# A change to a kernel

A Trainium2 kernel in Tile. Each change is traced through the code before it is run; then its result is given, and at the end why.

## The inputs

From the reference program:

~~~python
D_MODEL = 1024
BATCH = 1
SEQ = 512
DEPTH = 2
ATT_HEADS = 8
ATT_KV_HEADS = 2
HEAD_DIM = 64
IDX_HEADS = 8
IDX_DIM = 64
TOPK_MAX = 256
Q_BLOCK = 128
ROPE_THETA = 10000.0
RWKV_HEADS = 4
RWKV_HEAD = 64
RWKV_DECAY_LORA = 32
RWKV_A_LORA = 32
RWKV_MV_LORA = 32
RWKV_GATE_LORA = 64
RWKV_GN_EPS = 64e-5
GDN_HEADS = 4
GDN_HEAD = 64
GDN_CONV = 4
GDN_CHUNK = 64
D_FF = 2816
NORM_EPS = 1e-6
ATT_W = ATT_HEADS * HEAD_DIM
KV_W = ATT_KV_HEADS * HEAD_DIM
RWKV_W = RWKV_HEADS * RWKV_HEAD
GDN_W = GDN_HEADS * GDN_HEAD
MIX_W = ATT_W + RWKV_W + GDN_W
ATT_SPLITS = (ATT_W, KV_W, KV_W, IDX_HEADS * IDX_DIM, IDX_DIM, IDX_HEADS)
RWKV_SPLITS = (RWKV_W, RWKV_W, RWKV_W, RWKV_DECAY_LORA, RWKV_A_LORA, RWKV_GATE_LORA)
GDN_SPLITS = (GDN_W, GDN_W, GDN_W, GDN_W, GDN_HEADS, GDN_HEADS)
RWKV_IN = sum(RWKV_SPLITS)
GROUP_SPLITS = (sum(ATT_SPLITS), RWKV_IN, sum(GDN_SPLITS))
IN_W = sum(GROUP_SPLITS)
GRID_W = 64
CTX_LEN = 256
N_EVEN = (DEPTH + 1) // 2
N_ODD = DEPTH // 2
def setup_inputs(seed=0):
    out = dict(first_inputs(seed))
    for name, value in second_inputs(seed + 1).items():
        if name != "x":
            out[name + "_2"] = value
    return out
def setup_inputs(seed=0):
    import zlib
    import numpy as np
    out = dict(_drawn_inputs(seed))
    spreads = {}
    factors = {'att_q_norm': 8.0,
     'att_k_norm': 8.0,
     'rwkv_a0': 3.08,
     'rwkv_gn_w': 5.625,
     'rwkv_gn_b': 5.206,
     'rwkv_v0': 8.0,
     'rwkv_v_down': 7.233,
     'rwkv_v_up': 7.099,
     'gdn_o_norm': 4.679,
     'ctx_2': 6.401,
     'ada_b_2': 2.751,
     'norm1_g_2': 2.783,
     'norm2_g_2': 4.311,
     'q_norm_g_2': 8.0,
     'kv_norm_g_2': 8.0,
     'q_gain_2': 8.0,
     'k_gain_2': 8.0}
    for name, (base, spread) in spreads.items():
        noise = np.random.default_rng([zlib.crc32(name.encode()), seed]).standard_normal(out[name].shape)
        drawn = base * np.exp(spread * noise) if base else spread * noise
        out[name] = __import__('jax').numpy.asarray(drawn.astype(out[name].dtype))
    for name, factor in factors.items():
        out[name] = (out[name] * factor).astype(out[name].dtype)
    return out
~~~

## The kernel

This version passes the check below. Parts that the changes do not touch are left out, as marked.

~~~python
from contextlib import ExitStack, contextmanager
import math
import numpy as np
import concourse.bass as bass
import concourse.tile as tile
from concourse import mybir
from concourse._compat import with_exitstack
F32 = mybir.dt.float32
F32R = mybir.dt.float32r
I32 = mybir.dt.int32
BF16 = mybir.dt.bfloat16
AF = mybir.ActivationFunctionType
ALU = mybir.AluOpType
AX = mybir.AxisListType
D = 1024
T = 512
F = 2816
KD = D // 128
NF = F // 128
SL = 1024
EPS = 1e-6
# ... lines 22 to 28 stand in the diff
    same = (i[:, None] // 64) == (i[None, :] // 64)
    le = (i[:, None] <= i[None, :])
# ... lines 31 to 33 left out
    pos = np.arange(T, dtype=f)
# ... lines 35 to 62 left out
_PO = {}
# ... lines 64 to 78 left out
class Net:
    def __init__(self, ctx, tc, cst):
        self.ctx, self.tc, self.nc = ctx, tc, tc.nc
        nc = self.nc
        self.xp = ctx.enter_context(tc.tile_pool(name="xp", bufs=1))
        self.sm = ctx.enter_context(tc.tile_pool(name="sm", bufs=2))
        self.fp = ctx.enter_context(tc.tile_pool(name="fp", bufs=1))
        self.wraw = ctx.enter_context(tc.tile_pool(name="wraw", bufs=3))
        self.whi = ctx.enter_context(tc.tile_pool(name="whi", bufs=2))
        self.wlo = ctx.enter_context(tc.tile_pool(name="wlo", bufs=2))
        self.ps = ctx.enter_context(tc.tile_pool(name="ps", bufs=1, space=bass.MemoryType.PSUM))
        self.dr = ctx.enter_context(tc.tile_pool(name="dr", bufs=1, space=bass.MemoryType.DRAM))
        self.cst = self.xp.tile([128, _CN], F32, name="cst")
        self.reset = self.xp.tile([128, T], BF16, name="reset")
# ... lines 93 to 98 stand in the diff
    def phase(self):
        self.base += 400000
        self.next = {}
        self.tc.cur_priority = self.base
    @contextmanager
    def stream(self, tag, level):
        old, pri = self.tag, self.tc.cur_priority
        key = (tag, level)
        self.tag, self.tc.cur_priority = tag, self.next.get(key, self.base + int(level * 40000))
        yield
        self.next[key] = self.tc.cur_priority
        self.tag, self.tc.cur_priority = old, pri
    def c(self, name):
        o, n = _CO[name]
# ... lines 113 to 121 stand in the diff
    def slab(self, src, k, n):
        nc = self.nc
        raw = self.wraw.tile([128, SL], F32, tag="wraw", name="wraw")
        hi = self.whi.tile([128, SL], F32R, tag="whi", name="whi")
        lo = self.wlo.tile([128, SL], F32R, tag="wlo", name="wlo")
        nc.sync.dma_start(out=raw[:, :k * n].rearrange("p (k n) -> p k n", k=k), in_=src)
        nc.scalar.copy(out=hi[:, :k * n], in_=raw[:, :k * n])
# ... lines 129 to 136 left out
    def split(self, src, hi, lo):
        self.nc.scalar.copy(out=hi, in_=src)
        self.nc.vector.tensor_sub(out=lo, in0=src, in1=hi.bitcast(F32))
# ... lines 140 to 145 left out
        for _ in range(3):
# ... lines 147 to 150 left out
    def split_x(self, x, g):
        nc = self.nc
        hi, lo = [], []
# ... lines 154 to 171 left out
            nc.tensor.matmul(b[:, t * 128:(t + 1) * 128], lhsT=bc(rc[:, t:t + 1], [128, 128]), rhs=self.c("ident"),
                             start=(t == 0), stop=(t == nt - 1))
# ... lines 174 to 176 left out
    def sumsq(self, xs, w=T):
# ... lines 178 to 186 left out
    def split_mod(self, x, G, sh, w=T, tag="xs"):
        nc = self.nc
        _, r = self.rms(self.sumsq(x, w), "od", w // 128, EPS)
        per = T // w
        hi, lo = [], []
# ... lines 192 to 202 left out
    def ffn(self, x, xs, wg, wu, wd, scale):
        nc = self.nc
        xh, xl, r = xs
        hh, hl = [], []
        for f0 in range(0, NF, 2):
            tags = ("pj", "pj", "c", "c") if f0 % 4 == 0 else ("a", "a", "x", "x")
            pb = [[self.bank("pg", tags[2 * i + j]) for j in range(2)] for i in range(2)]
# ... lines 210 to 216 left out
            for i in range(2):
                t1, t2 = self.f("t1"), self.f("t2")
                if r is not None:
                    nc.vector.tensor_mul(out=t1, in0=pb[i][0], in1=r)
                    nc.scalar.activation(out=t1, in_=t1, func=AF.Silu)
                    nc.vector.tensor_mul(out=t2, in0=pb[i][1], in1=r)
                    nc.vector.tensor_mul(out=t2, in0=t1, in1=t2)
                else:
# ... lines 225 to 232 stand in the diff
        nc = self.nc
        nk = len(order)
        for half in range(2):
            pb = [self.bank(f"pd{d}", t) for d, t in enumerate(("a", "a", "x", "x") if (half == 0) == (first == "a") else ("pj", "pj", "c", "c"))]
            for i0 in range(0, nk, 2):
                f0 = order[i0]
                wh, wl = self.slab(w[f0 * 128:(f0 + 2) * 128, half * 512:(half + 1) * 512]
# ... lines 240 to 248 left out
class Mix:
    def __init__(self, net, l, x, par, w_in, lup, v_down, v_up, w_out, vfirst, fill=lambda: None):
# ... lines 251 to 253 left out
        self.sm = net.sm
        (self.xh, self.xl, self.r), self.rc = net.split_x(x, self.p("mix_norm"))
        xd = n.dr.tile([128, KD, T], F32, name=f"xd{l}")
        for k in range(KD):
            nc.sync.dma_start(out=xd[:, k], in_=x[k])
        self.lp = net.xp.tile([128, 256], F32, tag="lp", name="lp")
        nc.scalar.dma_start(out=self.lp, in_=lup)
        if l:
            self.v_down, self.v_up = v_down, v_up
# ... lines 263 to 268 stand in the diff
            self.kr.append(self.rwkv_kr(0))
        with chain("x", 1):
            self.index_in()
        with chain("a"):
            self.kr.append(self.rwkv_kr(1))
# ... lines 274 to 304 stand in the diff
            for i in (4, 5, 6, 7):
                self.yh[i], self.yl[i] = n.f("yh", F32R), n.f("yl", F32R)
                n.split(self.y[i], self.yh[i], self.yl[i])
        x[:] = [n.f("x", tag="x") for _ in range(KD)]
        with n.stream("w", 5):
            for k in range(KD):
                nc.sync.dma_start(out=x[k], in_=xd[:, k])
# ... lines 312 to 315 left out
    def proj_fm(self, c0, n=128):
        with self.n.stream("w", 2):
# ... lines 318 to 321 left out
            P = self.n.f("pz")
            self.nc.vector.tensor_mul(out=P[:n], in0=b[:n], in1=self.r[:n])
        return P
    def proj_tm(self, c0, evac, tiles=range(4)):
        with self.n.stream("w", 2):
            bs = [self.n.bank("pt") for _ in range(2)]
            for kh in range(2):
                wh, wl = self.n.slab(self.w_in[kh * 512:(kh + 1) * 512, c0:c0 + 256].rearrange("(k p) n -> p k n", p=128), 4, 256)
                for j, t in enumerate(tiles):
                    o = bs[j // 2][:, (j % 2) * 256:(j % 2 + 1) * 256]
                    for k in range(4):
                        kk = kh * 4 + k
                        ts = slice(t * 128, (t + 1) * 128)
# ... lines 335 to 343 left out
        self.nc.tensor.transpose(out, in_, self.n.c("ident")[:in_.shape[0], :in_.shape[0]])
# ... lines 345 to 351 left out
        nc.scalar.copy(out=self.xt, in_=b[:, :320].rearrange("p (t c) -> p t c", t=4))
    def rope_tables(self, g):
# ... lines 354 to 360 left out
        for h in range(2):
            o, s = slice(h * 32, h * 32 + 32), slice(32 - h * 32, 64 - h * 32)
            nc.gpsimd.tensor_mul(out=b[:, :, o], in0=sd[:, :, o], in1=bc(g3[:, :, s], [128, 4, 32]))
        return a, b
    def rope(self, x, a, b, nh, out):
        nc = self.nc
        x3 = x.rearrange("p (h c) -> p h c", h=nh)
        u3 = self.n.f("rpu")[:, :nh * 64].rearrange("p (h c) -> p h c", h=nh)
        w = lambda m: bc(m.rearrange("p (o c) -> p o c", o=1), [128, nh, m.shape[1]])
        for h in range(2):
            o, s = slice(h * 32, h * 32 + 32), slice(32 - h * 32, 64 - h * 32)
            nc.vector.tensor_mul(out=u3[:, :, o], in0=x3[:, :, s], in1=w(b[:, o]))
        nc.gpsimd.tensor_mul(out=out, in0=x3, in1=w(a))
        nc.vector.tensor_add(out=out, in0=out, in1=u3)
    def stack_q(self, x):
# ... lines 376 to 380 left out
        for e in range(2):
            q = self.n.f("qs", F32R)
            src = b[e * 64:(e + 1) * 64]
# ... lines 384 to 387 left out
    def proj_q(self, c0, tiles=range(4)):
# ... lines 389 to 393 left out
    def index_in(self):
        nc, n = self.nc, self.n
        sm = self.sm
# ... lines 397 to 437 left out
    def att_in(self):
        nc, n, sm = self.nc, self.n, self.sm
        kk, sq = n.f("kk"), n.f("ksq")
        self.v = n.f("v").rearrange("p (t c) -> p t c", t=4)
        def evac(t, b):
            nc.scalar.activation(out=kk[:, t * 128:(t + 1) * 128], in_=b[:, 0:128], func=AF.Copy, scale=self.rc[:, t:t + 1])
            nc.scalar.activation(out=self.v[:, t], in_=b[:, 128:256], func=AF.Copy, scale=self.rc[:, t:t + 1])
        self.proj_tm(592, evac)
        yield
        nc.scalar.activation(out=sq, in_=kk, func=AF.Square, scale=0.125)
        kss = n.s([128, 8], "kss", 1)
        nc.vector.tensor_reduce(out=kss, in_=sq.rearrange("p (h c) -> p h c", c=64), axis=AX.X, op=ALU.add)
        krs = n.rsqrt(kss, 8, EPS)
        ka, kb = self.rope_tables(self.p("k_norm"))
        b = [n.bank("kT") for _ in range(2)]
        for t in range(4):
            kr = n.f("kr")[:, :256].rearrange("p (g a c) -> p g a c", g=2, a=2)
            self.rope(kk[:, t * 128:(t + 1) * 128], ka[:, t], kb[:, t], 2, kr[:, :, 0, :])
            s = bc(krs[:, 2 * t:2 * t + 2].rearrange("p (g o) -> p g o", o=1), [128, 2, 64])
            nc.vector.tensor_mul(out=kr[:, :, 1, :], in0=kr[:, :, 0, :], in1=s)
            nc.gpsimd.tensor_copy(out=kr[:, :, 0, :], in_=kr[:, :, 1, :])
            for g in range(2):
                self.tr(b[g][:, t * 128:(t + 1) * 128], kr[:, g].rearrange("p a c -> p (a c)"))
        self.kh = [n.f(f"kh{g}", F32R) for g in range(2)]
        self.kl = [n.f(f"kl{g}", F32R) for g in range(2)]
        for g in range(2):
            n.split(b[g], self.kh[g], self.kl[g])
        self.qab = self.rope_tables(self.p("q_norm"))
        self.q = self.proj_q(848)
        qss = n.s([128, 32], "qss", 1)
        for t in range(4):
            sq = n.f("qsq")
            nc.scalar.activation(out=sq, in_=self.q[t], func=AF.Square, scale=0.125)
            nc.vector.tensor_reduce(out=qss[:, t * 8:(t + 1) * 8], in_=sq.rearrange("p (h c) -> p h c", c=64), axis=AX.X, op=ALU.add)
# ... lines 472 to 493 stand in the diff
                                               op0=ALU.add, op1=ALU.max, accum_out=mx[:, h:h + 1])
                c = slice(t * 8 + h, t * 8 + h + 1)
                hs = slice(h, h + 1)
                nc.vector.scalar_tensor_tensor(out=nb[:, hs], in0=mx[:, hs], scalar=-1.0, in1=qsc[:, c], op0=ALU.mult, op1=ALU.mult)
# ... lines 498 to 518 stand in the diff
        nc, n, sm = self.nc, self.n, self.sm
        n.uid += 1
        s1 = n.dr.tile([64, 2064], F32, name=f"s1_{n.uid}")
        s2 = n.dr.tile([2, 64, 256], F32, name=f"s2_{n.uid}")
# ... lines 523 to 526 left out
        for th in range(2):
# ... lines 528 to 538 left out
                                 in1=bc(X[:, s:s + 1, 0:m], [64, a, m]))
            nc.vector.tensor_add(out=X[:, s + 1:, 0:m], in0=X[:, s + 1:, 0:m], in1=tt)
        nc.vector.tensor_copy(out=x16[:, 1].rearrange("p (c r) -> p c r", c=16), in_=X.rearrange("p r c -> p c r"))
        q.dma_start(out=s2.rearrange("a p c -> p a c"), in_=x16)
        xs2 = n.f("xs16")
        X0, XT0 = self.half("X0"), self.half("XT0")
        m16 = n.c("m16").rearrange("p (o g c) -> p o g c", o=1, g=8)
        for a, t in enumerate((X0, XT0)):
            xs = xs2[:, a * 128:(a + 1) * 128].rearrange("p (i c) -> p i c", i=8)
            q.dma_start(out=xs, in_=s2[a].rearrange("(i g) (r c) -> g r i c", i=8, r=16))
            for th in range(2):
                nc.vector.tensor_mul(out=t[th].rearrange("p i (g c) -> p i g c", g=8),
                                     in0=bc(xs[:, th * 4:th * 4 + 4].rearrange("p i (o c) -> p i o c", o=1), [128, 4, 8, 16]),
                                     in1=bc(m16, [128, 4, 8, 16]))
        w2 = lambda m, k=2: bc(m.rearrange("p (o c) -> p o c", o=1), [128, k, m.shape[1]])
        for th in range(2):
            for e in range(2):
                L = G[th][e][:, :, 0:128]
                nc.vector.tensor_mul(out=L, in0=L, in1=w2(n.c("off16")))
# ... lines 558 to 563 left out
                fin(th, b.rearrange("p (i c) -> p i c", i=4))
        ST = self.half("ST")
        prod(X0, lambda th, i: G[th][i % 2][:, i // 2, 0:128], lambda h, b: nc.scalar.copy(out=ST[h], in_=b))
        v = R
        for _ in range(3):
            w = self.half("v")
            prod(ST, v, lambda h, b: nc.vector.tensor_add(out=w[h], in0=b, in1=R[h]))
            v = w
        WU = self.half("WU")
        if beta is None:
            prod(XT0, v, lambda h, b: nc.scalar.copy(out=WU[h], in_=b))
        else:
            prod(XT0, v, lambda h, b: nc.vector.tensor_mul(
# ... lines 577 to 579 left out
        es = lambda e: slice(e * 64, e * 64 + 64)
        tok = lambda th, u: slice(th * 256 + u * 128, th * 256 + u * 128 + 128)
        bR = n.bank("bR")
        for th, u, e in blocks:
# ... lines 584 to 589 left out
        for th in range(2):
            nc.gpsimd.memset(M[th], 0.0)
            nc.gpsimd.memset(B[th], 0.0)
        for cp in range(2):
# ... lines 594 to 605 left out
            for th in range(2):
                for e in range(2):
                    v = lambda a: a[es(e), cp::2, es(e)]
                    src = lambda a: b[es(e), a * 256 + th * 128:a * 256 + (th + 1) * 128].rearrange("p (u k) -> p u k", u=2)
# ... lines 610 to 613 left out
        for th, u, e in blocks:
# ... lines 615 to 633 left out
        self.nc.scalar.copy(out=w.rearrange("p (i c) -> p i c", i=8), in_=bc(y.rearrange("p (i o) -> p i o", o=1), [128, 8, 64]))
# ... lines 635 to 643 left out
    def shifted(self, c0, j, out):
        nc = self.nc
        P = self.proj_fm(c0)
        nc.scalar.activation(out=out, in_=P, func=AF.Copy, scale=self.omu[:, j:j + 1])
        nc.vector.scalar_tensor_tensor(out=out[:, 1:T], in0=P[:, 0:T - 1], scalar=self.p("mu", j), in1=out[:, 1:T],
                                       op0=ALU.mult, op1=ALU.add)
        return out
    def rwkv_in(self):
        nc, n = self.nc, self.n
        c0 = self.c0r = 1360
        self.omu, self.oka = n.s([128, 7], "omu", 1), n.s([128, 2], "oka", 1)
        nc.vector.tensor_scalar(out=self.omu, in0=self.p("mu"), scalar1=-1.0, scalar2=1.0, op0=ALU.mult, op1=ALU.add)
        nc.vector.tensor_scalar(out=self.oka, in0=self.p("k_a"), scalar1=-1.0, scalar2=1.0, op0=ALU.mult, op1=ALU.add)
        lo = self.lo = n.f("lo")
        self.shifted(c0 + 768, 6, lo)
        nc.scalar.activation(out=lo[0:32], in_=lo[0:32], func=AF.Tanh)
        nc.scalar.activation(out=lo[64:128], in_=lo[64:128], func=AF.Sigmoid)
        self.vs = [self.shifted(c0 + 512 + hp * 128, 4 + hp, n.f(f"v{hp}", tag="ca"[hp])) for hp in range(2)]
# ... lines 662 to 687 left out
    def rwkv(self, hp):
        nc, n, c0, v = self.nc, self.n, self.c0r, self.vs[hp]
        k, r = self.kr[hp]
        z = []
        for j in (slice(0, 32), slice(32, 64), slice(64, 128)):
            b = n.bank("z")
            nc.tensor.matmul(b, lhsT=self.lp[j, hp * 128:(hp + 1) * 128], rhs=self.lo[j], start=True, stop=True)
            z.append(b)
        sg, a, g = n.f("sg"), n.f("a"), n.f("g")
        nc.scalar.activation(out=sg, in_=z[0], func=AF.Sigmoid, bias=self.p("w0", hp))
        nc.scalar.activation(out=a, in_=z[1], func=AF.Sigmoid, bias=self.p("a0", hp))
        nc.scalar.copy(out=g, in_=z[2])
        cs = n.f("cs")
        nc.vector.tensor_tensor_scan(out=cs, data0=n.reset, data1=sg, initial=0.0, op0=ALU.mult, op1=ALU.add)
        nc.vector.tensor_sub(out=sg, in0=cs, in1=sg)
        sq = n.f("sq")
        nc.scalar.activation(out=sq, in_=k, func=AF.Square, scale=self.p("k_k", hp))
# ... lines 705 to 707 left out
        nc.vector.scalar_tensor_tensor(out=kkn, in0=k, scalar=self.p("k_k", hp), in1=b, op0=ALU.mult, op1=ALU.mult)
# ... lines 709 to 721 left out
        AR = [n.f("AR").rearrange("p (u a c) -> p u a c", u=2, a=2) for _ in range(2)]
        hv = lambda x, th: x[:, th * 256:(th + 1) * 256].rearrange("p (u c) -> p u c", u=2)
        for th in range(2):
            nc.vector.scalar_tensor_tensor(out=AR[th][:, :, 0, :], in0=hv(kkn, th), scalar=-1.0, in1=hv(e1, th), op0=ALU.mult, op1=ALU.mult)
            nc.vector.tensor_mul(out=AR[th][:, :, 1, :], in0=hv(r, th), in1=hv(e3, th))
        be, ka = n.f("be"), n.f("ka")
# ... lines 728 to 736 left out
        R = self.half("R")
# ... lines 738 to 740 left out
        b8 = b.rearrange("p (i c) -> p i c", i=8)
        for th in range(2):
            nc.scalar.copy(out=R[th][:, :, 0:64], in_=b8[:, th * 4:th * 4 + 4])
        BH, KH, V = [n.f(nm).rearrange("p (i c) -> p i c", i=8) for nm in ("BH", "KH", "V")]
        nc.scalar.copy(out=BH, in_=self.to_tm(bh))
        nc.scalar.copy(out=KH, in_=self.to_tm(kh))
# ... lines 747 to 777 stand in the diff
        bY = yield from self.core(GB, R, BH, RT, pc, (KH, V))
        y0, y = n.f("y0"), n.f("y")
        nc.vector.tensor_add(out=y0, in0=bY, in1=YE)
        b = n.bank("cen")
        nc.tensor.matmul(b, lhsT=n.c("cen"), rhs=y0, start=True, stop=True)
        nc.scalar.copy(out=y, in_=b)
        sq = n.f("sq")
        nc.scalar.activation(out=sq, in_=y, func=AF.Square)
        rs = n.rsqrt(self.compact(sq, "sel64"), 8, 64e-5)
        nc.vector.tensor_mul(out=y, in0=y, in1=self.spread(rs))
        nc.scalar.activation(out=y, in_=y, func=AF.Identity, scale=self.p("gn_w", hp), bias=self.p("gn_b", hp))
        nc.vector.tensor_add(out=y, in0=y, in1=bon)
        self.y[4 + hp] = n.f("yo", tag="xs")
        nc.vector.tensor_mul(out=self.y[4 + hp], in0=y, in1=g)
    def conv(self, c0, j, name):
        nc = self.nc
        P = self.proj_fm(c0)
        o, t = self.n.f(name), self.n.f("cv")
        nc.scalar.activation(out=t, in_=P, func=AF.Copy, scale=self.p("conv", 18 + j))
        for i in range(3):
            d = 3 - i
            nc.vector.scalar_tensor_tensor(out=t[:, d:T], in0=P[:, 0:T - d], scalar=self.p("conv", i * 6 + j), in1=t[:, d:T],
                                           op0=ALU.mult, op1=ALU.add)
# ... lines 801 to 803 left out
    def gdn_in(self):
        nc, n, sm = self.nc, self.n, self.sm
# ... lines 806 to 828 left out
    def gdn(self, hp):
        nc, n, sm, c0, g, eg = self.nc, self.n, self.sm, self.c0g, self.gg, self.eg
        hs = slice(2 * hp, 2 * hp + 2)
# ... lines 832 to 839 left out
        for src in (k, q):
# ... lines 841 to 854 left out
        for j, (src, sc) in enumerate(((k, rk), (q, rq))):
# ... lines 856 to 860 left out
        R = self.half("R")
        KH = n.f("KH").rearrange("p (i c) -> p i c", i=8)
# ... lines 863 to 865 left out
        for th in range(2):
            nc.vector.tensor_mul(out=R[th][:, :, 0:64], in0=b[:, th * 4:th * 4 + 4], in1=w8(kgs[:, th * 4:th * 4 + 4]))
        b = self.to_tm(v)
        for th in range(2):
# ... lines 870 to 872 left out
        for th in range(2):
# ... lines 874 to 878 left out
            for e in range(2):
# ... lines 880 to 888 left out
                es = slice(e * 64, e * 64 + 64)
# ... lines 890 to 895 left out
        nc.scalar.copy(out=w.rearrange("p (t e c) -> p t e c", t=4, e=2),
                              in_=bc(g[:, :, hs].rearrange("p t (e o) -> p t e o", o=1), [128, 4, 2, 64]))
# ... lines 898 to 902 left out
        bY = yield from self.core(GA, R, KH, qg, pc, beta=self.beta[:, :, hs].rearrange("p t (e o) -> p t e o", o=1))
        y = n.f("y")
        nc.scalar.copy(out=y, in_=bY)
        sq = n.f("sq")
# ... lines 907 to 913 stand in the diff
        self.n, self.tc, self.nc, self.par = net, net.tc, net.nc, par
        self.sm = net.sm
        self.tr = lambda out, in_: self.nc.tensor.transpose(out, in_, net.c("ident")[:in_.shape[0], :in_.shape[0]])
# ... lines 917 to 919 left out
    def ada(self, w, l):
# ... lines 921 to 931 left out
                raw = [n.wraw.tile([128, SL], F32, tag="wraw", name="wraw") for _ in range(2)]
# ... lines 933 to 947 left out
        G = n.xp.tile([128, 3, 8], F32, name=f"G{l}")
        for i, (c, j, nm) in enumerate(((0, 1, "norm1_g"), (0, 4, "norm2_g"), (1, 1, "norm1_g"))):
# ... lines 950 to 954 left out
    def proj(self, w, c0, m, hi, lo, width=T):
# ... lines 956 to 961 left out
    def gained(self, xs, g, w):
        nc, n = self.nc, self.n
        hs, ls = [], []
# ... lines 965 to 973 left out
    def latent_kv(self, w_in, hi, lo, w, pe):
# ... lines 975 to 982 left out
        nc.scalar.copy(out=t[:32, :w], in_=b[:32, :w])
# ... lines 984 to 986 left out
        nc.scalar.copy(out=pe, in_=b[:, 0:w // 4].rearrange("p (t c) -> p t c", c=32))
        rc, _ = n.rms(n.sumsq(ckv, w), "okv", w // 128, EPS)
# ... lines 989 to 995 stand in the diff
        cw = self.p("conv_w")
        nc.scalar.activation(out=t, in_=P, func=AF.Copy, scale=cw[:, 4 + j:5 + j])
        for i, to, fr in ((0, slice(1, T), slice(0, T - 1)), (2, slice(0, T - 1), slice(1, T))):
            nc.vector.scalar_tensor_tensor(out=t[:, to], in0=P[:, fr], scalar=cw[:, i * 4 + j:i * 4 + j + 1], in1=t[:, to],
                                           op0=ALU.mult, op1=ALU.add)
        nc.vector.tensor_mul(out=t, in0=t, in1=gate)
        return t
    def rope32(self, dst, src, t, nh):
# ... lines 1004 to 1009 left out
        for a in range(2):
            for b in range(2):
                nc.vector.tensor_mul(out=u[:, :, a, b], in0=s5[:, :, a, 1 - b], in1=bc(sn[:, :, a, b], [128, nh, 8]))
        nc.vector.tensor_mul(out=dst, in0=src, in1=bc(cos2[:, t:t + 1], [128, nh, 32]))
        nc.vector.tensor_add(out=dst, in0=dst, in1=u.rearrange("p h a b c -> p h (a b c)"))
# ... lines 1015 to 1020 stand in the diff
        with n.stream("c", 0):
            ct = [n.f("ctx") for _ in range(4)]
            for k in range(4):
                nc.sync.dma_start(out=ct[k].rearrange("p (k c) -> p k c", k=2), in_=ctx[:, 2 * k:2 * k + 2])
# ... lines 1025 to 1030 stand in the diff
            cq = [n.f("cq") for _ in range(3)]
            for j in range(3):
                nc.scalar.copy(out=cq[j], in_=self.proj(w_in, j * 128, 128, hh, hl))
            qrc, _ = n.rms(n.sumsq(cq), "oq", 4, EPS)
            qh, ql = self.gained(cq, self.p("q_norm_g"), T)
            lat[0], krc[0] = self.latent_kv(w_in, hh, hl, T, pe[:, 0:4])
        with n.stream("w", 3):
            ys.append(conv(0))
        with n.stream("c", 0):
# ... lines 1040 to 1045 left out
            for hp in range(4):
                wh, wl = n.slab(w_uq[:, hp * 192:(hp + 1) * 192].rearrange("(k p) n -> p k n", p=128), 3, 192)
                for th in range(2):
                    b = n.bank("q96")
                    for tt in range(2):
                        ts = slice((2 * th + tt) * 128, (2 * th + tt + 1) * 128)
# ... lines 1052 to 1071 left out
            nc.vector.tensor_scalar(out=qsc, in0=n.rsqrt(qss, 32, EPS), scalar1=96 ** -0.5, scalar2=None, op0=ALU.mult)
            pess = n.s([128, 6], "pess", 1)
            sq = n.f("pesq")[:, :192].rearrange("p (t c) -> p t c", t=6)
            nc.scalar.activation(out=sq, in_=pe, func=AF.Square, scale=96 ** -0.5)
            nc.vector.tensor_reduce(out=pess, in_=sq, axis=AX.X, op=ALU.add)
            nc.vector.tensor_mul(out=pe, in0=pe, in1=bc(kg[:, 64:96].rearrange("p (o c) -> p o c", o=1), [128, 6, 32]))
# ... lines 1078 to 1084 stand in the diff
                for t in range(6):
                    (lh, ll), ts = lat[t // 4], slice((t % 4) * 128, (t % 4 + 1) * 128)
                    b = n.bank("kv")
                    for k in range(2):
                        nc.tensor.matmul(b, lhsT=lh[k][:, ts], rhs=wh[:, k], start=(k == 0), stop=False)
                        nc.tensor.matmul(b, lhsT=lh[k][:, ts], rhs=wl[:, k], start=False, stop=False)
                        nc.tensor.matmul(b, lhsT=ll[k][:, ts], rhs=wh[:, k], start=False, stop=(k == 1))
                    b3 = b.rearrange("p (h a c) -> p h a c", h=4, a=2)
                    for a, d in enumerate((kn, V)):
                        nc.scalar.activation(out=d[t][:, half * 4:half * 4 + 4], in_=b3[:, :, a], func=AF.Copy,
                                             scale=krc[t // 4][:, t % 4:t % 4 + 1])
# ... lines 1096 to 1105 left out
        yh, yl = [None] * 8, [None] * 8
# ... lines 1107 to 1110 left out
        def keys(hp):
            Qs, Ks = [], []
            for e in range(2):
                b = n.bank("qT", "x")
                for t in range(4):
                    self.tr(b[:96, t * 128:(t + 1) * 128], q[hp][t // 2][:, t % 2, e])
                Qs.append((n.f("Qh", F32R)[:96], n.f("Ql", F32R)[:96]))
                n.split(b[:96], *Qs[e])
            k2 = []
            for th in range(3):
                k2.append(n.f("k2", tag="c")[:, 0:384].rearrange("p (t h c) -> p t h c", t=2, h=2))
                for tt in range(2):
                    t = 2 * th + tt
                    rs = krs[:, t, 2 * hp:2 * hp + 2].rearrange("p (h o) -> p h o", o=1)
                    nc.vector.tensor_mul(out=k2[th][:, tt, :, 0:64], in0=kn[t][:, 2 * hp:2 * hp + 2], in1=bc(rs, [128, 2, 64]))
                    nc.gpsimd.tensor_mul(out=k2[th][:, tt, :, 64:96], in0=bc(per[:, t:t + 1], [128, 2, 32]), in1=bc(rs, [128, 2, 32]))
            for e in range(2):
                b = n.bank("kT", "x")
                for t in range(4):
                    self.tr(b[:96, t * 128:(t + 1) * 128], k2[t // 2][:, t % 2, e])
                Ks.append((n.f("Kh", F32R)[:96], n.f("Kl", F32R)[:96]))
                n.split(b[:96], *Ks[e])
            b = n.bank("kT", "x")
            for e in range(2):
                for t in range(2):
                    self.tr(b[:96, (2 * e + t) * 128:(2 * e + t + 1) * 128], k2[2][:, t, e])
            Kc = (n.f("Kh", F32R)[:96], n.f("Kl", F32R)[:96])
            n.split(b[:96], *Kc)
            return Qs, [[Ks[e], tuple(k[:, e * 256:(e + 1) * 256] for k in Kc)] for e in range(2)]
        def attend(hp, Qs, Ks, t):
            ts = slice(t * 128, (t + 1) * 128)
            pT = [[None] * 2 for _ in range(2)]
            for e in range(2):
# ... lines 1144 to 1156 left out
                nc.vector.scalar_tensor_tensor(out=m[:, 3:4], in0=m[:, 2:3], scalar=-1.0, in1=c, op0=ALU.mult, op1=ALU.mult)
                ps = []
                for s, w in enumerate((T, 256)):
                    p = n.f("p2", tag="w")
                    nc.scalar.activation(out=p[:, :w], in_=bs[s][:, :w], func=AF.Exp, bias=m[:, 3:4], scale=c, accum_out=se[:, s:s + 1])
# ... lines 1162 to 1168 stand in the diff
                    for i in range(w // 128):
                        nc.tensor.matmul(b[:, i * 128:(i + 1) * 128], lhsT=ps[s][:, i * 128:(i + 1) * 128], rhs=dg,
                                         start=(i == 0), stop=(i == w // 128 - 1))
                    pT[e][s] = n.f("pT2", tag="c")
                    (nc.scalar.copy if s else nc.vector.tensor_copy)(out=pT[e][s][:, :w], in_=b[:, :w])
# ... lines 1174 to 1178 left out
            n.split(o[:, 0:128], yh[hp][:, ts], yl[hp][:, ts])
        with n.stream("a", 1):
            sets = [keys(0)]
            for hp in range(4):
                yh[hp], yl[hp] = n.f("yh", F32R, "xs"), n.f("yl", F32R, "xs")
# ... lines 1184 to 1191 stand in the diff
        hh, hl, _ = n.split_mod(x, self.G[1][:, 0], self.mv(1, 0))
        dh, dl = n.slab(cd.rearrange("(k p) n -> p k n", p=128), 2, 512)
        A = []
        for g in range(4):
            for t in range(4):
                ts = slice(t * 128, (t + 1) * 128)
                b = n.bank("f1", "pcaca"[len(A) % 5] + ("j" if len(A) % 5 == 0 else ""))
                for k in range(2):
# ... lines 1200 to 1206 stand in the diff
        Fh, Fl = [None] * 8, [None] * 8
        for half in range(2):
            banks = [n.bank("f2", tg) for tg in (("pj", "pj", "c", "c") if half == 0 else ("a", "a", "x", "x"))]
# ... lines 1210 to 1231 left out
def kernel_body(ctx: ExitStack, tc: tile.TileContext, a: dict, out: bass.AP):
# ... lines 1233 to 1246 left out
    for l in range(2):
        par = pars[l]
        P = lambda nm: par[:, _PO[nm][0]:_PO[nm][0] + 8]
# ... lines 1250 to 1275 left out
        for nm in ("w0", "a0", "k_k", "k_a", "r_k", "gn_w", "gn_b"):
            d[nm] = fm(i[f"rwkv_{nm}"][l])
        par.append(np.concatenate([d[k] for k, _ in _PF], 1))
    A, R = 1352, 1352 + 896
# ... lines 1280 to 1314 left out
~~~

## The check

Each version is built for the chip and then run in the instruction-level simulator with its race detector on. The run must end, and the outputs must be finite and agree with the reference within bounds. A version can fail by a data race, a semaphore race, a deadlock, NaN or inf, wrong values, a read of memory that it has not written, or a refusal by the build. The simulator fills memory that was never written with NaN and refuses most reads of bytes that still belong to an earlier tile. Tile gives a tile its slot at its first write; tiles of one tag take their slots in the order in which the code first writes them, while other ready work may be reordered; a deadlock over slots is found when the kernel is built. The race detector takes semaphore waits and drains, with what follows from them, as order. Queue order serves between TensorE's matmuls and transposes, except in the row-tile case below; on another engine it does not order a compute instruction's write after an earlier compute instruction's read, whatever the distance. It also counts as data races, when nothing orders them, two engines on one PSUM bank and 32-partition quadrant, reads included; two matmuls from different row tiles of one tiling mode into one bank and quadrant; and two Pool instructions in which different Q7 cores both read or both write the same 16 partitions, the cores being counted from each operand's start partition. A wait on an engine's compute instruction covers its earlier compute instructions. Most reads of SBUF or PSUM bytes last written under another tensor's name are refused, padding included.

## Change 1, to the kernel above

~~~diff
--- before.py
+++ after.py
@@ -22,7 +22,7 @@
 DEC = math.exp(-0.5)
 BIG = 1e30
 SEL = -3e38
-NXS, NC, NA, NW = 16, 24, 20, 6
+BUFS = {"xs": 16, "x": 8, "w": 4, "c": 17, "a": 15, "g": 14}
 BANKS = {"pj": 2, "c": 2, "a": 2, "x": 2}
 def _const_table():
     i = np.arange(128)
@@ -93,6 +93,7 @@
         nc.gpsimd.memset(self.reset, 1.0)
         nc.gpsimd.memset(self.reset[:, 0:T:64], 0.0)
         self.uid = 0
+        self.tags = ["cag"[i % 3] for i in range(36)] + ["c"] * 5 + ["a"] * 3
         self.tag = "w"
         self.base = 0
         self.next = {}
@@ -113,9 +114,9 @@
         return self.cst[:, o:o + n]
     def f(self, name="f", dt=F32, tag=None):
         tag = tag or self.tag
-        return self.fp.tile([128, T], dt, tag=tag, name=name, bufs={"xs": NXS, "c": NC, "a": NA, "w": NW, "x": KD}[tag])
+        return self.fp.tile([128, T], dt, tag=tag, name=name, bufs=BUFS[tag])
     def bank(self, name="bank", tag=None):
-        tag = tag or ("pj" if self.tag == "w" else self.tag)
+        tag = tag or {"w": "pj", "g": "x"}.get(self.tag, self.tag)
         return self.ps.tile([128, 512], F32, tag=tag, name=name, bufs=BANKS[tag])
     def s(self, shape, name, bufs=2):
         return self.sm.tile(shape, F32, tag=f"{self.tag}_{name}", name=name, bufs=bufs)
@@ -225,8 +226,7 @@
                     nc.scalar.activation(out=t1, in_=pb[i][0], func=AF.Silu)
                     nc.vector.tensor_mul(out=t2, in0=pb[i][1], in1=t1)
                 for l in (hh, hl):
-                    n = len(hh) + len(hl)
-                    l.append(self.f("h", F32R, "a" if n % 2 == 0 and n < 2 * NA else "c"))
+                    l.append(self.f("h", F32R, self.tags[len(hh) + len(hl)]))
                 self.split(t2, hh[-1], hl[-1])
         self.down(x, hh, hl, wd, list(range(NF)), scale)
     def down(self, x, hh, hl, w, order, scale, first="a"):
@@ -263,6 +263,10 @@
         self.kr = []
         self.y, self.yh, self.yl = [None] * 8, [None] * 8, [None] * 8
         chain = lambda tag="c", level=0: n.stream(tag, level)
+        def go(part, tag="c", level=0):
+            with n.stream(tag, level):
+                next(part, None)
+        r0, r1, g0, g1, at = self.rwkv(0), self.rwkv(1), self.gdn(0), self.gdn(1), self.att_in()
         self.misc()
         with chain():
             self.rwkv_in()
@@ -274,31 +278,27 @@
         with chain("x", 1):
             for t in range(1, 4):
                 self.index(t)
-        def go(part, tag="c", level=0):
-            with n.stream(tag, level):
-                return next(part, True)
-        r0, r1, g0, g1, at = self.rwkv(0), self.rwkv(1), self.gdn(0), self.gdn(1), self.att_in()
         go(r0)
         go(r1, "a")
+        go(at, "g", 1)
         with chain():
             self.gdn_in()
         go(g0)
-        go(at, "a", 3)
         go(r0)
+        go(at, "g", 1)
+        go(g1, "a")
         go(r1, "a")
         go(g0)
-        go(at, "a", 3)
-        go(g1)
+        go(g1, "a")
+        with chain("g", 1):
+            self.att(0, "x", "x")
+            self.att(1, "x", "x")
         go(g0)
-        with chain("a", 3):
-            self.att(0)
-        go(g1)
-        with chain("a", 3):
-            self.att(1)
-        go(g1)
-        with chain("a", 3):
-            for t in range(2, 4):
-                self.att(t)
+        go(g1, "a")
+        with chain("g", 1):
+            self.att(2, "x", "pj")
+            self.att(3, "x", "pj")
+            self.att_out()
         with n.stream("w", 4):
             fill()
         with n.stream("c", 1):
@@ -472,22 +472,28 @@
         qrs = n.rsqrt(qss, 32, EPS)
         self.qsc = n.s([128, 32], "qsc", 1)
         nc.vector.tensor_scalar(out=self.qsc, in0=qrs, scalar1=0.125, scalar2=None, op0=ALU.mult)
+        self.o = []
+    def att_out(self):
+        n = self.n
         for i in range(4):
             self.yh[i], self.yl[i] = n.f(f"yh{i}", F32R, "xs"), n.f(f"yl{i}", F32R, "xs")
-    def att(self, t):
+            for t in range(4):
+                ts = slice(t * 128, (t + 1) * 128)
+                n.split(self.o[t][:, i * 128:(i + 1) * 128], self.yh[i][:, ts], self.yl[i][:, ts])
+    def att(self, t, sb, pb):
         nc, n, sm = self.nc, self.n, self.sm
         self.rope(self.q[t], self.qab[0][:, t], self.qab[1][:, t], 8, self.q[t].rearrange("p (h c) -> p h c", h=8))
         qs = self.stack_q(self.q[t])
         w = (t + 1) * 128
         mx, nb, se, ri = [n.s([128, 8], f"sx{j}") for j in range(4)]
-        o = n.bank("o", "x")
+        o = n.bank("o", pb)
         qsc = self.qsc
         for g in range(2):
-            p = [n.f("p") for _ in range(4)]
-            dg = [n.s([128, 128], "dg", 4) for _ in range(4)]
+            p = [n.f("p", tag="x") for _ in range(4)]
+            dg = [n.sm.tile([128, 128], F32, tag="dg", name="dg", bufs=4) for _ in range(4)]
             for r in range(4):
                 h = g * 4 + r
-                b = n.bank("s")
+                b = n.bank("s", sb)
                 nc.tensor.matmul(b[:, :w], lhsT=qs[h], rhs=self.kh[g][:, :w], start=True, stop=False)
                 nc.tensor.matmul(b[:, :w], lhsT=qs[h], rhs=self.kl[g][:, :w], start=False, stop=True)
                 nc.vector.tensor_tensor_reduce(out=p[r][:, :w], in0=b[:, :w], in1=self.msk[t], scale=1.0, scalar=-3e38,
@@ -498,21 +504,21 @@
                 nc.scalar.activation(out=p[r][:, :w], in_=p[r][:, :w], func=AF.Exp, bias=nb[:, hs],
                                      scale=qsc[:, c], accum_out=se[:, hs])
                 nc.vector.reciprocal(out=ri[:, hs], in_=se[:, hs])
-                nc.vector.tensor_scalar(out=dg[r], in0=n.c("ident"), scalar1=ri[:, hs], scalar2=None, op0=ALU.mult)
+                nc.scalar.activation(out=dg[r], in_=n.c("ident"), func=AF.Copy, scale=ri[:, hs])
             for s in range(t + 1):
-                b = n.bank("pT", "x")
+                b = n.bank("pT", pb)
                 for r in range(4):
                     nc.tensor.matmul(b[:, r * 128:(r + 1) * 128], lhsT=p[r][:, s * 128:(s + 1) * 128], rhs=dg[r],
                                      start=(r == 0), stop=(r == 3))
-                pT = n.f("pT")
+                pT = n.f("pT", tag="x")
                 (nc.scalar.copy if s % 2 else nc.vector.tensor_copy)(out=pT, in_=b)
                 for e in range(2):
                     nc.tensor.matmul(o[e * 64:(e + 1) * 64, g * 256:(g + 1) * 256],
                                      lhsT=self.v[:, s, g * 64:g * 64 + 64],
                                      rhs=pT.rearrange("p (a e q) -> p a e q", a=2, e=2)[:, :, e, :],
                                      start=(s == 0 and g == 0), stop=(s == t and g == 1))
-        for i in range(4):
-            n.split(o[:, i * 128:(i + 1) * 128], self.yh[i][:, t * 128:(t + 1) * 128], self.yl[i][:, t * 128:(t + 1) * 128])
+        self.o.append(n.f("oe"))
+        nc.scalar.copy(out=self.o[t], in_=o)
     def half(self, name):
         return [self.n.f(name).rearrange("p (i c) -> p i c", i=4) for _ in range(2)]
     def core(self, G, R, KH, RT, PC, extra=None, beta=None):
@@ -747,31 +753,32 @@
         nc.scalar.copy(out=V, in_=self.to_tm(v))
         mask = n.cst[:, _CO["strict"][0]:_CO["strict"][0] + 256]
         m2 = bc(mask.rearrange("p (o c) -> p o c", o=1), [128, 2, 256])
-        GB, GK = [[[n.f(nm).rearrange("p (u c) -> p u c", u=2) for e in range(2)] for th in range(2)] for nm in ("GB", "GK")]
-        for src, dst in ((be, GB), (ka, GK)):
-            for th in range(2):
-                for e in range(2):
-                    es = slice(e * 64, e * 64 + 64)
-                    b = n.bank("G")
-                    for u in range(2):
-                        t = th * 2 + u
-                        nc.tensor.matmul(b[:, u * 256:(u + 1) * 256], lhsT=src[es, t * 128:(t + 1) * 128],
-                                         rhs=AR[th][es, u].rearrange("p a c -> p (a c)"), start=(u == 0), stop=(u == 1))
-                    nc.vector.tensor_mul(out=dst[th][e], in0=b.rearrange("p (u c) -> p u c", u=2), in1=m2)
-        b = n.bank("LV")
-        for i in range(8):
-            th, u, e = i // 4, i // 2 % 2, i % 2
-            nc.tensor.matmul(b[:, i * 64:(i + 1) * 64], lhsT=GK[th][e][:, u, 0:128], rhs=V[:, i], start=(i == 0), stop=(i == 7))
-        b8 = b.rearrange("p (i c) -> p i c", i=8)
+        GB = [[n.f("GB").rearrange("p (u c) -> p u c", u=2) for e in range(2)] for th in range(2)]
+        def within(src, dst, th):
+            for e in range(2):
+                es = slice(e * 64, e * 64 + 64)
+                b = n.bank("G")
+                for u in range(2):
+                    t = th * 2 + u
+                    nc.tensor.matmul(b[:, u * 256:(u + 1) * 256], lhsT=src[es, t * 128:(t + 1) * 128],
+                                     rhs=AR[th][es, u].rearrange("p a c -> p (a c)"), start=(u == 0), stop=(u == 1))
+                nc.vector.tensor_mul(out=dst[e], in0=b.rearrange("p (u c) -> p u c", u=2), in1=m2)
         for th in range(2):
-            nc.scalar.copy(out=R[th][:, :, 64:128], in_=b8[:, th * 4:th * 4 + 4])
-        b = n.bank("YE")
-        for i in range(8):
-            th, u, e = i // 4, i // 2 % 2, i % 2
-            nc.tensor.matmul(b[e * 64:(e + 1) * 64, (th * 2 + u) * 128:(th * 2 + u + 1) * 128], lhsT=V[:, i], rhs=GK[th][e][:, u, 128:256],
-                             start=(i < 2), stop=(i > 5))
+            within(be, GB[th], th)
         YE = n.f("YE")
-        nc.scalar.copy(out=YE, in_=b)
+        for th in range(2):
+            GK = [n.f("GK").rearrange("p (u c) -> p u c", u=2) for e in range(2)]
+            within(ka, GK, th)
+            b = n.bank("LV")
+            for i in range(4):
+                nc.tensor.matmul(b[:, i * 64:(i + 1) * 64], lhsT=GK[i % 2][:, i // 2, 0:128], rhs=V[:, th * 4 + i], start=(i == 0), stop=(i == 3))
+            nc.scalar.copy(out=R[th][:, :, 64:128], in_=b[:, 0:256].rearrange("p (i c) -> p i c", i=4))
+            b = n.bank("YE")
+            for i in range(4):
+                u, e = i // 2, i % 2
+                nc.tensor.matmul(b[e * 64:(e + 1) * 64, u * 128:(u + 1) * 128], lhsT=V[:, th * 4 + i], rhs=GK[e][:, u, 128:256],
+                                 start=(i < 2), stop=(i > 1))
+            nc.scalar.copy(out=YE[:, th * 256:(th + 1) * 256], in_=b[:, 0:256])
         RT = n.f("RT")
         for th in range(2):
             nc.gpsimd.tensor_copy(out=hv(RT, th), in_=AR[th][:, :, 1, :])
@@ -907,7 +914,7 @@
         nc.scalar.activation(out=sq, in_=y, func=AF.Square)
         rs = n.rsqrt(self.compact(sq, "sel64"), 8, EPS)
         nc.vector.scalar_tensor_tensor(out=y, in0=y, scalar=self.p("o_norm", 0), in1=self.spread(rs), op0=ALU.mult, op1=ALU.mult)
-        self.y[6 + hp] = n.f("yo", tag="xs" if hp == 0 else "c")
+        self.y[6 + hp] = n.f("yo", tag="xs")
         nc.vector.tensor_mul(out=self.y[6 + hp], in0=y, in1=z)
 class Block2:
     def __init__(self, net, par):
@@ -989,7 +996,7 @@
         return self.gained(ckv, self.p("kv_norm_g"), w), rc
     def conv(self, w_in, hh, hl, j):
         nc, n = self.nc, self.n
-        gate, P, t = [n.f(nm) for nm in ("gate", "cz", "cv")]
+        gate, P, t = n.f("gate"), n.f("cz"), n.f("cv", tag="g")
         nc.scalar.copy(out=gate, in_=self.proj(w_in, 672 + j * 128, 128, hh, hl))
         nc.scalar.copy(out=P, in_=self.proj(w_in, 672 + 512 + j * 128, 128, hh, hl))
         nc.vector.tensor_mul(out=P, in0=self.proj(w_in, 672 + 1024 + j * 128, 128, hh, hl), in1=P)
@@ -1015,6 +1022,7 @@
     def mla(self, x, ctx, w_in, w_uq, w_ukv, w_o):
         nc, n, sm = self.nc, self.n, self.sm
         G, mv = self.G[0], self.mv
+        xd = n.dr.tile([128, KD, T], F32, name="xd2")
         px = n.xp.tile([128, 12, 32], F32, tag="px", name="px")
         pe, per = px[:, 0:6], px[:, 6:12]
         lat, krc = [None] * 2, [None] * 2
@@ -1025,6 +1033,8 @@
             ch, cl, _ = n.split_mod([ct[k // 2][:, (k % 2) * 256:(k % 2 + 1) * 256] for k in range(KD)], G[:, 2], mv(0, 0, 1), 256, "c")
             lat[1], krc[1] = self.latent_kv(w_in, ch, cl, 256, pe[:, 4:6])
         hh, hl, _ = n.split_mod(x, G[:, 0], mv(0, 0))
+        for k in range(KD):
+            nc.sync.dma_start(out=xd[:, k], in_=x[k])
         conv = lambda j: self.conv(w_in, hh, hl, j)
         ys = []
         with n.stream("a", 0):
@@ -1078,7 +1088,7 @@
             for t in range(4):
                 self.rope32(per[:, t:t + 1], pe[:, t:t + 1], t, 1)
             nc.vector.tensor_copy(out=per[:, 4:6], in_=pe[:, 4:6])
-            kn, V = [[n.f(nm).rearrange("p (h c) -> p h c", h=8) for _ in range(6)] for nm in ("kn", "V")]
+            kn, V = [[n.f(nm, tag=tg).rearrange("p (h c) -> p h c", h=8) for _ in range(6)] for nm, tg in (("kn", "c"), ("V", "x"))]
             kss = n.s([128, 48], "kss2", 1)
             for half in range(2):
                 wh, wl = n.slab(w_ukv[:, half * 512:(half + 1) * 512].rearrange("(k p) n -> p k n", p=128), 2, 512)
@@ -1162,7 +1172,7 @@
                     ps.append(p)
                 nc.vector.tensor_add(out=se[:, 2:3], in0=se[:, 0:1], in1=se[:, 1:2])
                 nc.vector.reciprocal(out=se[:, 3:4], in_=se[:, 2:3])
-                dg = n.s([128, 128], "dg", 4)
+                dg = n.sm.tile([128, 128], F32, tag="dg", name="dg", bufs=4)
                 nc.vector.tensor_scalar(out=dg, in0=n.c("ident"), scalar1=se[:, 3:4], scalar2=None, op0=ALU.mult)
                 for s, w in enumerate((T, 256)):
                     b = n.bank("pT2", "pj")
@@ -1184,8 +1194,12 @@
                 for t in range(4):
                     attend(hp, *sets[hp], t)
                     if t == 0 and hp < 3:
-                        sets.append(keys(hp + 1))
+                        with n.stream("ga"[hp % 2], 1):
+                            sets.append(keys(hp + 1))
+        x[:] = [n.f("x", tag="x") for _ in range(KD)]
         with n.stream("w", 4):
+            for k in range(KD):
+                nc.sync.dma_start(out=x[k], in_=xd[:, k])
             n.down(x, yh, yl, w_o, [4, 5, 6, 7, 0, 1, 2, 3], mv(0, 2), "p")
     def fourier(self, x, cd, ct, w_f):
         nc, n = self.nc, self.n
@@ -1200,7 +1214,7 @@
                     nc.tensor.matmul(b, lhsT=hh[2 * g + k][:, ts], rhs=dh[:, k], start=(k == 0), stop=False)
                     nc.tensor.matmul(b, lhsT=hh[2 * g + k][:, ts], rhs=dl[:, k], start=False, stop=False)
                     nc.tensor.matmul(b, lhsT=hl[2 * g + k][:, ts], rhs=dh[:, k], start=False, stop=(k == 1))
-                tag = "c" if len(A) < 12 else "a"
+                tag = "c" if len(A) < 8 else "a" if len(A) < 15 else "g"
                 a, c = n.f("Ah", F32R, tag), n.f("Al", F32R, tag)
                 n.split(b, a, c)
                 A.append((a, c))
~~~

### Trace

**1. Hunks in order.**
- Pool `fp`: `BUFS = {"xs": 16, "x": 8, "w": 4, "c": 17, "a": 15, "g": 14}`; new tag "g", whose banks come from "x".
- `ffn`: 44 `h` tiles take their tags from `self.tags`.
- `Mix`: new order of `go`; `at` runs in "g", g1 in "a"; `att` is called with bank tags; `att_out` is added.
- `att`: `p` and `pT` in tag "x", `dg` in one shared `sm` tag and built by ScalarE, output evacuated to `oe`.
- `rwkv`: `GK` is built per `th`; LV and YE banks are halved.
- `gdn`: `y[7]` moves to "xs".
- `Block2`: `cv` in "g"; x is spilled to `xd2` and reloaded; `V` in "x", `kn` in "c"; keys alternate "g" and "a".
- `fourier`: 16 c, 14 a, 2 g tiles.

**2. Space.** The old `fp` slots were 16+24+20+6+8 = 74. The new ones are 16+8+4+17+15+14 = 74. Each is 2 KiB, so `fp` keeps 148 KiB. `dg` had four slots under `a_dg` and now has four under `dg`. Small `g_` statistics and new `a_` names for g1 grow `sm` by little. The full total cannot be formed.

**3. `ffn`.** `["cag"[i % 3] for i in range(36)]` gives 12 c, 12 a, 12 g; the tail adds 5 c and 3 a, giving 17, 15 and 12. The index is `len(hh) + len(hl)`: 0 then 1 on the first pair, 42 and 43 on the last, inside the list of 44. All 44 stay live until `down`. They fit exactly, and c and a are full. `t1` and `t2` use "w": two pairs, four slots. Banks are explicit. No cycle here.

**4. Generators.** Does each one reach its end? r0, r1 and at get two `go` calls as before; g0 and g1 get three as before. The moved definitions create generator objects and run nothing until `next`. `self.o = []` is set in the second part of `at`, ahead of `att(0, ...)`. The first `go(at)` needs `self.rc`, which `__init__` sets earlier. `att_out` follows four `att` calls, so `self.o[t]` exists for t = 0..3.

**5. Tag "g" in attention.** Live on entry to `att(0)`, counting `qab` as two tiles: `v`, 2 `kh`, 2 `kl`, 2 `qab`, 4 `q` = 11. `rpu` adds one, two `qs` tiles make 14. `rpu` ends after the rope and q[0] ends after the stacking transposes, then `oe` takes a slot. At t = 1: 7 + 3 q + 1 `oe` + `rpu` + 2 `qs` = 14. At t = 3: 7 + 1 + 3 + 1 + 2 = 14. The sum is constant and fits exactly, taking `stack_q` as two tiles as its `for e in range(2)` shows.

**6. Tag "x" in attention.** Four `p` and one `pT` need five of eight slots. The x inputs are released once copied to `xd`. Could `self.msk` hold too many? Its allocation is left out. `for t in range(1, 4): self.index(t)` makes three masks there; three would give 3+4+1 = 8, while four would give nine and a cycle. The printed lines do not decide this; it stays a risk.

**7. PSUM in `att`.** With `pb="x"`, `o`, `s` and `pT` share two banks. First writes in code order: four `s`, `pT`, `o`, then the rest alternate in the other bank. `s` is released after `tensor_tensor_reduce`, `pT` after its copy. With `pb="pj"`, `o` holds one and `pT` rotates in the other; projections precede these in code. The two `kT` banks fill "x", and nothing between them in `att_in` takes a bank. Tile serializes different engines on one bank.

The `o` group keeps its flags: the start at s = 0, g = 0 clears each quadrant's bank bits, so g = 1 overwrites its columns, as the Trainium skill's PSUM page describes.

**8. `dg` and `oe`.** `nc.scalar.activation(out=dg[r], in_=n.c("ident"), func=AF.Copy, scale=ri[:, hs])` takes a per-partition scale, which the skill's ScalarE page allows. It writes all 128 columns. `nc.scalar.copy(out=self.o[t], in_=o)` reads all 512 columns, all written by g = 0,1 and both `e`. `att_out` reads column block i of tile t, the same elements the old split read.

**9. `rwkv` halves.** For th = 0, i = 0..3: `V[:, th * 4 + i]`, u = i//2, e = i%2, agreeing with the old i = th·4+u·2+e. LV starts at i = 0 over 128 partitions, writes columns 0:256 and reads 0:256. YE: i = 0 starts quadrants 0-1, i = 1 starts quadrants 2-3; i = 2,3 land on columns with cleared bits and overwrite. All [128, 256] are written before the copy. `YE[:, 0:256]` and `[:, 256:512]` cover the tile. `GK` now takes two slots at a time.

**10. "xs" and the chains.** xh/xl fill the 16 slots until projections end. `y[4]` waits for one of those, and g1's projections come later in code. Does g1 need "a" slots that r1 holds? `proj_fm` writes `pz` under "w", so the projections themselves need no "a" slot, up to four pending. r1 at its yield holds about 13 of 15. Where `core` and `gdn` yield is left out; this is tight but not shown to close a cycle. Later, four `yo` plus eight `yh`/`yl` give 12 of 16.

**11. `mla` spill.** `nc.sync.dma_start(out=xd[:, k], in_=x[k])` follows `split_mod`; the reload reads `xd[:, k]` into new x tiles. Tile tracks both accesses and makes the waits. `x[:] =` edits the caller's list, so `down` and later users get written tiles. V takes six of eight "x" slots after the old x is read, and the reload waits for V's last reader. No later use of the old x handle is printed.

**12. `mla` slots.** `keys` makes 4+4+2 = 10 wide tiles. keys(0) in a, keys(1) in g, keys(2) in a after keys(0) ends: 10 of 15 and 10 of 14, with four `cv` in g making 14 at most. `p2` needs two of four "w". Tag "c": q eight (two per hp, if in the stream's tag), `kn` six, `k2` three, at most 17 together. While `kn` is filled, lat[1] may also sit in c: two packed tiles give 16, four unpacked would give 18. `gained` is left out, though it takes `w`, which `split_mod` uses to pack.

**13. `fourier`.** len(A) < 8: 16 c of 17; 8..14: 14 a of 15; 15: 2 g. Fits. The tags of Fh and Fl are left out.

**14. Weighing.** No printed line yields a race, wrong index, illegal operand or unwritten read. The only serious danger is a slot deadlock in c (lat[1]) or x (masks), both on unseen lines; the counts that can be formed land exactly on the new constants, which suits a measured budget. The riskiest new access is the reload of x, closed by the DMA from `xd` into fresh tiles ahead of `n.down`. The forecast is a pass, with deadlock the main alternative.

Verdict before the run: it passes the check (chance of passing: 66 in 100).

### Result

The version deadlocked.

~~~text
DeadlockException: Deadlock detected!
Tile v_3635 (needed by I-3642, InstTensorTensor from kernel.py::576) is waiting for a slot of tag 'c' of pool 'fp' (bufs=17); all of that tag's slots are held by BH_3474, GB_3495, GB_3496, GB_3497, GB_3498, KH_3475, RT_3560, R_3465, R_3466, ST_3621, ST_3622, V_3476, XT0_3609, XT0_3610, YE_3515, bon_3436, g_3395.
Tile GK_3907 (needed by I-3915, InstTensorTensor from kernel.py::765) is waiting for a slot of tag 'a' of pool 'fp' (bufs=15); all of that tag's slots are held by AR_3838, AR_3839, BH_3864, GB_3885, GB_3886, GB_3887, GB_3888, GK_3906, KH_3865, R_3855, R_3856, V_3866, bon_3826, g_3785, ka_3845.
Tile YE_3922 (needed by I-3923, InstMatmult from kernel.py::779) is waiting for a slot of tag 'a' of pool 'ps' (bufs=2); all of that tag's slots are held by G_3912, LV_3916.
Tile pz_4911 (needed by I-4912, InstTensorTensor from kernel.py::323) is waiting for a slot of tag 'w' of pool 'fp' (bufs=4); all of that tag's slots are held by pz_4341, pz_4382, pz_4423, pz_4464.
Tile pf_4968 (needed by I-4969, InstMatmult from kernel.py::135) is waiting for a slot of tag 'pj' of pool 'ps' (bufs=2); all of that tag's slots are held by pf_4886, pf_4927.
Tile wraw_6618 (needed by I-6620, InstDMACopy from kernel.py::941) is waiting for a slot of tag 'wraw' (without tag= or offset=, a tile's tag is its name) of pool 'wraw' (bufs=3); all of that tag's slots are held by wraw_6609, wraw_6610, wraw_6617.
Tile s_6344 (needed by I-6345, InstMatmult from kernel.py::497) is waiting for a slot of tag 'x' of pool 'ps' (bufs=2); all of that tag's slots are held by s_6328, s_6336.
If the tiles on a line above must be live at the same time, raise bufs= for their tag or give some of them another tag.
  line 1324, in kernel: with tile.TileContext(nc) as tc:
~~~

## Trying a fix

`v_3635` finds all 17 "c" slots held: 13 rwkv tiles (`GB` four, `R` two, `BH`, `KH`, `V`, `YE`, `RT`, `bon`, `g`) plus `XT0` and `ST`; `half("v")` makes 19. In "a", `GK_3907` is a sixteenth tile, against 15. The constants 24 and 20 became 17 and 15 in `BUFS`, setting both off; the other lines likely follow. A repair must supply four slots per head at constant space. Tag "g" is empty until `at`, so `g`, `BH`, `KH`, `V`, `YE`, `RT` and the passing `GK` fit: at most 13 of 14, then 12 plus `kk` and `v`. `go(r1, "a")` must end before `at` continues; that also keeps g1's tiles from joining r1's in "a". With `ffn`'s tags as they are, raising `bufs` to 19 in both "c" and "a" would cost space or starve `ffn`.

~~~diff
--- before.py
+++ after.py
@@ -286,7 +286,7 @@
         go(g0)
         go(r0)
+        go(r1, "a")
         go(at, "g", 1)
         go(g1, "a")
-        go(r1, "a")
         go(g0)
         go(g1, "a")
@@ -700,5 +700,5 @@
             nc.tensor.matmul(b, lhsT=self.lp[j, hp * 128:(hp + 1) * 128], rhs=self.lo[j], start=True, stop=True)
             z.append(b)
-        sg, a, g = n.f("sg"), n.f("a"), n.f("g")
+        sg, a, g = n.f("sg"), n.f("a"), n.f("g", tag="g")
         nc.scalar.activation(out=sg, in_=z[0], func=AF.Sigmoid, bias=self.p("w0", hp))
         nc.scalar.activation(out=a, in_=z[1], func=AF.Sigmoid, bias=self.p("a0", hp))
@@ -748,5 +748,5 @@
         for th in range(2):
             nc.scalar.copy(out=R[th][:, :, 0:64], in_=b8[:, th * 4:th * 4 + 4])
-        BH, KH, V = [n.f(nm).rearrange("p (i c) -> p i c", i=8) for nm in ("BH", "KH", "V")]
+        BH, KH, V = [n.f(nm, tag="g").rearrange("p (i c) -> p i c", i=8) for nm in ("BH", "KH", "V")]
         nc.scalar.copy(out=BH, in_=self.to_tm(bh))
         nc.scalar.copy(out=KH, in_=self.to_tm(kh))
@@ -766,7 +766,7 @@
         for th in range(2):
             within(be, GB[th], th)
-        YE = n.f("YE")
+        YE = n.f("YE", tag="g")
         for th in range(2):
-            GK = [n.f("GK").rearrange("p (u c) -> p u c", u=2) for e in range(2)]
+            GK = [n.f("GK", tag="g").rearrange("p (u c) -> p u c", u=2) for e in range(2)]
             within(ka, GK, th)
             b = n.bank("LV")
@@ -780,5 +780,5 @@
                                  start=(i < 2), stop=(i > 1))
             nc.scalar.copy(out=YE[:, th * 256:(th + 1) * 256], in_=b[:, 0:256])
-        RT = n.f("RT")
+        RT = n.f("RT", tag="g")
         for th in range(2):
             nc.gpsimd.tensor_copy(out=hv(RT, th), in_=AR[th][:, :, 1, :])
~~~

At `v`, each rwkv head keeps `GB`, `R`, `bon`, `XT0`, `ST` and `v`, 13 tiles, under both 17 and 15. Tag "g" peaks at 14 when `at` writes `kk` and `v`. Space is unchanged. The risk is a second shortage: g1 in "a" counts about 15 of 15 at `v`, and its left-out preparation may need more, as may g0 beside r0 in "c". Chance of passing: 52 in 100.

The patched version passed the check.

The pass confirms the slot shortage, and the patch cures it for the check; no chip ran it. "A repair must supply four slots per head" is false: "c" was two short. "`go(r1, "a")` must end before `at` continues" guessed at hidden yields, untested alone. In the shared "g", r1's first writes now come after those of r0's first part.

## Why change 1 failed

The message gives the rule: a tile first written while all slots of its tag are held waits, and here only later work of the same stream could free one. In "c", ST and R feed the very product that waits, XT0 is needed only after the `v` loop and g only at the tail.

Before the change the same sets fitted: 19 in "c" under 24, and 19 in "a" under 20.

On a chip. The build stops while the instructions are being ordered, so no program exists and nothing reaches a chip.

The trace in hindsight. Step 10 is the wrong one: "r1 at its yield holds about 13 of 15" was not summed from the lines, and "not shown to close a cycle" put the question on hidden yields. Step 9 noted that `GK` "now takes two slots at a time" without adding the pair to the tiles already live in "a". No step counted "c" inside `core`; step 12 counted it only for `mla`. The tiles g, R, BH, KH, V, GB, YE, RT, XT0, ST and `v` are allocated in printed lines and come to 18 even without bon.

Step 14 took exact fits elsewhere as "a measured budget", and its "only serious danger" left out the shortage in "c" and "a" that printed lines show. One of them, the 14 in "g" of step 5, is an overcount: `qab` is one tile, and `rpu` and q[t] end before the `qs` tiles are written, so the attention peak is 11. Its feared deadlocks, lat[1] in "c" and the masks in "x", did not occur: the patched version keeps 17 and 8 slots there and passes.

To carry over. When a change cuts `bufs` of a tag or moves tiles into it, sum the live tiles of every stream that uses the tag at its widest point, including tiles written early and read late. A stream whose own live set exceeds the slots, with none freed until the waiting tile is written, deadlocks whatever the interleaving.
